# A change to a kernel

A Trainium2 kernel in Tile for eight cores. Each change is traced through the code before it is run; then its result is given, and at the end why.

## The inputs

From the reference program:

~~~python
D_MODEL = 2048
BATCH = 1
SEQ = 256
DEPTH = 2
Q_BLOCK = 128
ROPE_THETA = 500000.0
ROPE_FRACTION_DENOM = 4
NORM_EPS = 1e-6
A_HEADS = 4
A_QK_DIM = 64
A_V_DIM = 128
B_HEADS = 4
B_HEAD_DIM = 128
IDX_HEADS = 8
IDX_DIM = 64
IDX_TOPK_MAX = 256
C_HEADS = 8
C_NOPE_DIM = 128
C_ROPE_DIM = 64
C_QK_DIM = C_NOPE_DIM + C_ROPE_DIM
C_V_DIM = 128
C_KV_RANK = 512
N_BRANCHES = 3
A_OUT = A_HEADS * A_V_DIM
B_OUT = B_HEADS * B_HEAD_DIM
C_OUT = C_HEADS * C_V_DIM
MIX_WIDTH = A_OUT + B_OUT + C_OUT
IN_WIDTHS = (
    A_HEADS * 2 * A_QK_DIM,
    A_HEADS * 2 * A_QK_DIM,
    A_OUT,
    B_HEADS * B_HEAD_DIM,
    B_HEAD_DIM,
    B_HEAD_DIM,
    IDX_HEADS * IDX_DIM,
    IDX_DIM,
    IDX_HEADS,
    C_HEADS * C_QK_DIM,
    C_KV_RANK,
    C_ROPE_DIM,
    N_BRANCHES * D_MODEL,
)
IN_WIDTH = sum(IN_WIDTHS)
D_FF = ((8 * D_MODEL + 3 * 256 - 1) // (3 * 256)) * 256
kernel_name = 'hybrid_gated_diff_dsa_mla_block'
_drawn_inputs = setup_float32
def setup_float32(seed: int = 0) -> dict:
    key = jax.random.key(0)
    ks = jax.random.split(key, 20)
    def nrm(k, shape, scale):
        return jax.random.normal(k, shape, jnp.float32) * scale
    def gain(k, n):
        return 1.0 + 0.02 * jax.random.normal(k, (DEPTH, n), jnp.float32)
    return {
        'x': nrm(ks[0], (BATCH, SEQ, D_MODEL), 1.0),
        'attn_norm': gain(ks[1], D_MODEL),
        'w_in': nrm(ks[2], (DEPTH, D_MODEL, IN_WIDTH), D_MODEL ** -0.5),
        'a_q_norm': gain(ks[3], A_QK_DIM),
        'a_k_norm': gain(ks[4], A_QK_DIM),
        'a_lambda': nrm(ks[5], (DEPTH, 4, A_QK_DIM), 0.1),
        'a_sub_norm': gain(ks[6], A_V_DIM),
        'b_q_norm': gain(ks[7], B_HEAD_DIM),
        'b_k_norm': gain(ks[8], B_HEAD_DIM),
        'idx_k_norm': gain(ks[9], IDX_DIM),
        'c_q_norm': gain(ks[10], C_QK_DIM),
        'c_kv_norm': gain(ks[11], C_KV_RANK),
        'w_kv_b': nrm(ks[12], (DEPTH, C_KV_RANK, C_HEADS * (C_NOPE_DIM + C_V_DIM)), C_KV_RANK ** -0.5),
        'c_k_norm': gain(ks[13], C_QK_DIM),
        'w_branch': nrm(ks[14], (DEPTH, MIX_WIDTH, D_MODEL), MIX_WIDTH ** -0.5),
        'w_out': nrm(ks[15], (DEPTH, D_MODEL, D_MODEL), D_MODEL ** -0.5),
        'ffn_norm': gain(ks[16], D_MODEL),
        'w_gate_up': nrm(ks[17], (DEPTH, D_MODEL, 2 * D_FF), D_MODEL ** -0.5),
        'w_down': nrm(ks[18], (DEPTH, D_FF, D_MODEL), D_FF ** -0.5),
    }
def setup_float32(seed=0):
    import zlib
    import numpy as np
    out = dict(_drawn_inputs(seed))
    spreads = {}
    factors = {'attn_norm': 3.419,
     'a_q_norm': 8.0,
     'a_k_norm': 8.0,
     'a_sub_norm': 7.711,
     'b_q_norm': 8.0,
     'b_k_norm': 8.0,
     'idx_k_norm': 6.831,
     'c_q_norm': 8.0,
     'c_kv_norm': 8.0,
     'c_k_norm': 8.0,
     'ffn_norm': 2.701}
    for name, (base, spread) in spreads.items():
        noise = np.random.default_rng([zlib.crc32(name.encode()), seed]).standard_normal(out[name].shape)
        drawn = base * np.exp(spread * noise) if base else spread * noise
        out[name] = __import__('jax').numpy.asarray(drawn.astype(out[name].dtype))
    for name, factor in factors.items():
        out[name] = (out[name] * factor).astype(out[name].dtype)
    return out
def setup_inputs():
    return {k: jnp.asarray(v).astype(jnp.bfloat16) for k, v in setup_float32(0).items()}
~~~

## The kernel

This version passes the check below. Parts that the changes do not touch are left out, as marked.

~~~python
import math
import ml_dtypes
import numpy as np
import concourse.bass as bass
from concourse import mybir
BF = mybir.dt.bfloat16
F32 = mybir.dt.float32
F16 = mybir.dt.float16
A = mybir.AluOpType
AF = mybir.ActivationFunctionType
AX = mybir.AxisListType
ALL = ("core_a", "core_b", "hbm")
GROUPS = [list(range(8))]
D = 2048
# ... lines 15 to 48 left out
def _tables():
# ... lines 50 to 61 left out
    c2, s2 = _cs(64, 16, pos)
# ... lines 63 to 75 left out
    idb = np.eye(128, dtype=np.float32)
# ... lines 77 to 96 left out
def kernel(tc, ins, outs):
    nc = tc.nc
    pid = nc.sync.partition_id()
# ... lines 100 to 103 left out
    d_f16 = nc.inline_tensor(f16t, name="t_f16")
# ... lines 105 to 108 left out
    dma = nc.sync.dma_start
    from contextlib import ExitStack
    with ExitStack() as es:
        cpool = es.enter_context(tc.sbuf_pool(name="const", bufs=1))
        wpool = es.enter_context(tc.sbuf_pool(name="wts", bufs=NW))
        rpool = es.enter_context(tc.sbuf_pool(name="recv", bufs=1))
        kx = es.enter_context(tc.sbuf_pool(name="wkx", bufs=2))
        phase = ExitStack()
        def open_phase(name):
            return phase.enter_context(tc.sbuf_pool(name=name, bufs=1, reuse_waits="tile"))
        k1 = open_phase("start")
        pp = es.enter_context(tc.psum_pool(name="pp", bufs=1))
        def ps(tag, dt=F32, cols=512):
            return pp.tile([128, cols], dt, name="ps" + tag, tag=tag, bufs={"mm": 2, "sm": 2}.get(tag, 1))
        def mmt():
            return ps("mm")
# ... lines 125 to 130 stand in the diff
        nbf = bft.shape[1]
        tbf = cpool.tile([128, nbf], BF, name="tbf")
# ... lines 133 to 140 stand in the diff
        nc.vector.memset(one1[:], 1.0)
        one32 = cpool.tile([128, 128], F32, name="one32")
        nc.vector.memset(one32[:], 1.0)
        gr = cpool.tile([64, 128], BF, name="gr")
# ... lines 145 to 152 left out
        def wdma(out, in_):
            d = nc.sync.dma_start(out=out, in_=in_)
            if len(hist) >= WFREE:
                tc.add_manual_dep(d.ins, hist[-WD], mybir.DependencyInfo(mybir.DependencyClass.Sync, mybir.DependencyReason.DATA), reason="weight load depth")
            hist.append(d.ins.name)
        def load_rest(l, part, t=None):
# ... lines 159 to 184 left out
        def load_gu(l):
            w = w_gu[l]
            gs, us = [], []
# ... lines 188 to 198 left out
        def load_dn(l):
            t = []
            for q in range(3):
                g = wtile()
                for s in range(2):
                    kb = q * 2 + s
# ... lines 205 to 208 left out
        def load_kvb(l):
            w = cpool.tile([128, 4, 256], BF, name="wkvb")
            wdma(out=w[:], in_=kv(w_kv[l]))
            return w
        W = {}
# ... lines 214 to 248 stand in the diff
        W["kvb", 0] = load_kvb(0)
        xsh = cpool.tile([128, 2, 256], BF, name="xsh")
# ... lines 251 to 257 stand in the diff
            return tcm[:, o:o + n]
        id32, ones = T("id32"), one32[:]
        id16 = tf16[:]
        W["gates", 0] = load_gates(0)
        W["br", 0] = load_cols(w_br[0], None)
        W["out", 0] = load_cols(w_o[0], None)
# ... lines 264 to 270 stand in the diff
        g_t = cpool.tile([128, 3, 2, 256], F16, name="g_t")
        hbuf = rpool.tile([128, 8, 2, 256], F16, name="hbuf")
        st8 = rpool.tile([8, 256], F32, name="st8")
        def tt(eng, o, a, b, op):
            eng.tensor_tensor(out=o, in0=a, in1=b, op=op)
        def rsq(dst, ss, n, rows_, lo=0):
            nc.scalar.activation(dst, ss, AF.Ln, scale=1.0 / n, bias=eps[lo:lo + rows_])
            nc.scalar.activation(dst, dst, AF.Exp, scale=-0.5)
        def xchg(stream, pairs, outs_):
            with tc.collective(replica_groups=GROUPS, shared_outs=outs_, sems=1, stream=stream) as cc:
                (recv,) = cc.sems
                inc = 0
                for dst, src, kw in pairs:
                    inc += cc.remote_dma_broadcast_einops(dst, src, remote_sem=recv, **kw)
                cc.wait_inc(recv, inc, acquire=outs_)
        H = [slice(0, 128), slice(128, 256)]
        hlo_t = rpool.tile([128, 8, 2, 256], F16, name="hlo", tag="rAC")
        h16 = hbuf[:].rearrange("p r j t -> p (r j) t")
        hl16 = hlo_t[:].rearrange("p r j t -> p (r j) t")
# ... lines 290 to 310 stand in the diff
        def late_params():
            gp = smt(BF)
            nc.tensor.transpose(gp[:, 0:64], gr[:], idb[0:64, 0:64])
            nc.vector.tensor_copy(gT[:], gp[:, 0:64])
        def late_params2():
            for j in range(2):
                tp = smt(BF)
                for b in range(2):
                    nc.tensor.transpose(tp[:, H[b]], xsh[:, b, j * 128:(j + 1) * 128], idb)
                nc.scalar.activation(xs[:, j, :], tp[:, 0:256], AF.Copy)
            for l in range(2):
                li = 0.8 - 0.6 * math.exp(-0.3 * l)
                pr = cpool.tile([128, 2, 64], F32, name="lampr")
                lv = load_la(l)[:].rearrange("p (a b d) -> p a b d", a=2, b=2)
                tt(nc.gpsimd, pr[:], lv[:, :, 0, :], lv[:, :, 1, :], A.mult)
                sm = cpool.tile([128, 2], F32, name="lamsm")
                nc.vector.tensor_reduce(out=sm[:], in_=pr[:], axis=AX.X, op=A.add)
                ex = cpool.tile([128, 2], F32, name="lamex")
                nc.scalar.activation(ex[:], sm[:], AF.Exp)
                nl = cpool.tile([128, 1], F32, name=f"nlam{l}")
                tt(nc.vector, nl[:], ex[:, 1:2], ex[:, 0:1], A.subtract)
                nc.vector.tensor_scalar(nl[:], nl[:], 1.0, -li, A.mult, A.add)
                gs_ = cpool.tile([128, 1], F32, name=f"gsub{l}")
                nc.vector.tensor_scalar(gs_[:], G("sub", l), 1.0 - li, 0.0, A.mult, A.add)
                nlam[2 * l], nlam[2 * l + 1] = nl, gs_
        def send_h(h, gname, gl):
            hs = kx.tile([128, 2, 128], F16, name="hs")
            sqx = kx.tile([128, 2, 128], BF, name="sqx")
            for j in range(2):
                nc.scalar.activation(hs[:, j, :], xs[:, j, H[h]], AF.Copy, scale=G(gname, gl, j))
            tt(nc.vector, sqx[:], xs[:, :, H[h]], xs[:, :, H[h]], A.mult)
            sp = smt()
            for j in range(2):
                nc.tensor.matmul(sp[0:1, 0:128], oneb[:, 0:1], sqx[:, j, :], start=(j == 0), stop=(j == 1))
            sps = kx.tile([1, 128], F32, name="sps")
# ... lines 346 to 351 stand in the diff
        class Attn:
            pass
        def wsl(t, a, b):
            return lambda kb: t[:, kb, a:b]
        def attn_proj(l):
            first = l == 0
# ... lines 358 to 376 stand in the diff
                n = t1 - t0
                if j == 0:
# ... lines 379 to 385 stand in the diff
                    nc.vector.tensor_scalar(z[:], z[:], -40.0, 0.0, A.max, A.add)
# ... lines 387 to 393 stand in the diff
            nm = k.tile([128, n], F32, name="nm" + nm_)
            su = k.tile([128, n], F32, name="su" + nm_)
            for i, (a, b) in enumerate(blocks):
                nc.vector.tensor_reduce(out=nm[:, i:i + 1], in_=s[:, a:b], axis=AX.X, op=A.max, negate=True)
            nc.vector.tensor_scalar(nm[:], nm[:], scale, 0.0, A.mult, A.add)
            for i, (a, b) in enumerate(blocks):
                nc.scalar.activation(p[:, a:b], s[:, a:b], AF.Exp, bias=nm[:, i:i + 1], scale=scale, accum_out=su[:, i:i + 1])
# ... lines 401 to 420 stand in the diff
            QT = F32 if first else F16
            SQ = F32 if first else BF
            ET = F32 if first else F16
            one_, blk_ = (ones, T("blk")) if first else (oneb, blkb)
            rA_, rB_, rK_, rQ_, id_ = (T("rotA"), T("rotB"), T("rotK"), T("rotQ"), id32) if first else (rotAb, rotBb, rotKb, rotQb, idb)
            wkvb = W["kvb", l]
            done = set()
            def rope_in(x_, g, cos, sin, us, uc):
                nc.vector.scalar_tensor_tensor(out=us, in0=x_, scalar=g, in1=sin, op0=A.mult, op1=A.mult)
                nc.vector.scalar_tensor_tensor(out=uc, in0=x_, scalar=g, in1=cos, op0=A.mult, op1=A.mult)
            def rope_mm(dst, rot, id_, us, uc):
                nc.tensor.matmul(dst, rot, us, start=True, stop=False)
                nc.tensor.matmul(dst, id_, uc, start=False, stop=True)
# ... lines 434 to 441 stand in the diff
                ys = tl("ys", ET)
                tt(nc.vector, ys[:], S.p0[:, 0:256], rstd[:], A.mult)
                xchg("e1", [(e1[:], ys[:], dict(repeat="R p t -> S p R t"))], [e1[:]])
            def send_q():
                yq = tl("yq", ET)
                tt(nc.vector, yq[:], S.p1[:, 0:256], rstd[:], A.mult)
                xchg("q", [(rq[:], yq[:], dict(rearrange="R p (S t) -> S p R t"))], [rq[:]])
            yA = tl("yA", QT)
            yC = k.tile([128, 2, 256], QT, name="yC", tag="yC")
            def evac_a():
# ... lines 452 to 458 stand in the diff
                for b in range(2):
                    nc.tensor.matmul(rp[:, b:b + 1], rstd[:, H[b]], id32[:, 0:1], start=True, stop=True)
# ... lines 461 to 467 stand in the diff
                for i, (q, kk) in enumerate(parts):
                    nc.tensor.matmul(s[:, 0:128], q[:, 0:128], kk[:, 0:128], start=(i == 0), stop=False)
                nc.tensor.matmul(s[:, 0:128], idb, mkb, start=False, stop=True)
# ... lines 471 to 487 left out
            def chain_A():
                sq, rn = tl("Asq", SQ, tag="A1"), tl("Arn", tag="A1")
                us, uc = tl("Aus", QT, tag="A2"), tl("Auc", QT, tag="A3")
                nc.scalar.activation(sq[:], yA[:], AF.Square)
                rope_in(yA[:], G("A", l), T("cA"), T("sA"), us[:], uc[:])
                ss = ps("P2")
                nc.tensor.matmul(ss[:, 256:512], blk_, sq[:], start=True, stop=True)
                rsq(rn[:], ss[:, 256:512], 64, 128)
                rp = smt()
                rope_mm(rp[:, 0:256], rA_, id_, us[:], uc[:])
                qA = k.tile([64, 256], QT, name="qA", tag="A2")
                kA = k.tile([64, 256], QT, name="kA", tag="A3")
                tt(nc.vector, qA[:], rp[0:64, 0:256], rn[0:64], A.mult)
                tt(nc.vector, kA[:], rp[64:128, 0:256], rn[64:128], A.mult)
# ... lines 502 to 528 stand in the diff
                for kb in range(4):
                    nc.scalar.activation(chi[:, kb, :], e1[:, kb, :], AF.Copy, scale=G("ckv", l, kb))
                if first:
# ... lines 532 to 545 stand in the diff
                nc.vector.tensor_copy(rkc[:], pk[:, 256:258])
                for i in range(n):
# ... lines 548 to 575 stand in the diff
            gq = k.tile([128, 2, 256], F32, name="gq")
            nc.gpsimd.tensor_copy(gq[64:128], tper[64:128, 0:2, :])
# ... lines 578 to 584 stand in the diff
                us2, uc2 = tl("Bus", QT), tl("Buc", QT)
                nc.scalar.activation(sq2[64:128], e1[64:128, 6, :], AF.Square)
                rope_in(e1[:, 6, :], G("K", l), T("cK"), T("sK"), us[:], uc[:])
                nc.scalar.activation(sq[:], e1[:, 4, :], AF.Square)
                pi = ps("P1")
                nc.tensor.matmul(pi[64:128, 256:512], one_[64:128, 64:128], sq2[64:128], start=True, stop=True)
                rope_mm(pi[:, 0:256], rK_, id_, us[:], uc[:])
                rn2, rn = tl("Irn", tag="I1"), tl("Brn", tag="B1")
                rsq(rn2[64:128], pi[64:128, 256:512], 64, 64, lo=64)
                kI = tl("kI", QT, tag="I2")
# ... lines 595 to 601 left out
                pi = ps("P1")
# ... lines 603 to 614 left out
                pt = ps("P1", F16)
# ... lines 616 to 619 left out
            def chain_Bq():
                sq = tl("Qsq", SQ, tag="Q1")
                us, uc = tl("Qus", QT, tag="Q2"), tl("Quc", QT)
# ... lines 623 to 629 left out
                pq = ps("P0")
# ... lines 631 to 636 left out
                nc.scalar.activation(qI[64:128], pq[64:128, 0:256], AF.Copy)
                sel = k.tile([128, 2, 32], F32, name="sel")
                tt(nc.vector, sel[:], pq[:, 384:448].rearrange("p (g t) -> p g t", g=2), T("dm").unsqueeze(1).to_broadcast([128, 2, 32]), A.mult)
                rnq = k.tile([64, 4, 32], F32, name="rnq")
# ... lines 641 to 648 stand in the diff
                for g in range(2):
                    nc.tensor.matmul(pr[:, g * 256:(g + 1) * 256], qI[64:128, g * 128:(g + 1) * 128], kIs[0][64:128], start=True, stop=True)
                nc.scalar.activation(rel[:].rearrange("p g k -> p (g k)"), pr[:], AF.Relu)
                yield
                sc = ps("P0")
                for g in range(2):
                    nc.tensor.matmul(sc[0:32, 0:256], sel[:, g, :], rel[:, g, :], start=(g == 0), stop=(g == 1))
                wrk = k.tile([32, 256], F32, name="wrk")
                tt(nc.vector, wrk[:], sc[0:32, 0:256], tper[0:32, 2, :], A.add)
                m8 = k.tile([32, 8], F32, name="m8", bufs=2)
# ... lines 659 to 672 stand in the diff
                nc.tensor.matmul(sB[:, 0:256], repb[0:32, :], mB[:], start=False, stop=True)
                p = tl("pB", F16)
                softmax(sB, [(0, 256)], p, 128 ** -0.5, k, "B")
                yield
                pt = ps("P0", F16)
                for b in range(2):
                    nc.tensor.transpose(pt[:, H[b]], p[:, H[b]], id16)
                pts = tl("ptsB", F16)
                nc.scalar.activation(pts[:], pt[:, 0:256], AF.Copy)
                yield
# ... lines 683 to 753 stand in the diff
            F = Attn()
            acts = [kf.tile([128, 6, 128], F16, name=f"act{h}") for h in range(2)]
            rd = rpool.tile([128, 2, 8, 256], F16, name="rd", tag="e1")
# ... lines 757 to 780 left out
            def down(h):
                part = kf.tile([128, 2048], F16, name="part", bufs=2)
# ... lines 783 to 800 left out
            def reduce(h):
                pr = smt()
                for R in range(8):
                    nc.tensor.matmul(pr[:, 0:256], id16, rd[:, h, R, :], start=(R == 0), stop=(R == 7 and l == 0))
# ... lines 805 to 810 stand in the diff
                    fo = kx.tile([128, 256], BF, name="fo")
                    nc.vector.tensor_copy(fo[:], pr[:, 0:256])
                    xchg(f"o{h}", [(fin[:, h], fo[:], dict(repeat="R p c -> S p R c"))], [fin[:, h]])
                    nc.sync.dma_start(out=out[0, H[h], :].rearrange("p (r c) -> p r c", r=8), in_=fin[:, h])
            F.reduce = reduce
# ... lines 816 to 842 stand in the diff
        F = ffn(0, kf)
        W["rest", 1] = load_rest(1, 0)
        load_rest(1, 1, W["rest", 1])
# ... lines 846 to 859 left out
        S = attn_proj(1)
# ... lines 861 to 868 left out
        phase.close()
        S.k = open_phase("attn1")
# ... lines 871 to 891 stand in the diff
        fin = rpool.tile([128, 2, 8, 256], BF, name="fin", tag="rAC")
        F = ffn(1, kf)
# ... lines 894 to 901 left out
~~~

## The check

Each version is built for the chip and then run in the instruction-level simulator with its race detector on. The run must end, and the outputs must be finite and agree with the reference within bounds. A version can fail by a data race, a semaphore race, a deadlock, NaN or inf, wrong values, a read of memory that it has not written, or a refusal by the build. The simulator fills memory that was never written with NaN and refuses most reads of bytes that still belong to an earlier tile. Tile gives a tile its slot at its first write; tiles of one tag take their slots in the order in which the code first writes them, while other ready work may be reordered; a deadlock over slots is found when the kernel is built.

## Change 1, to the kernel above

~~~diff
--- before.py
+++ after.py
@@ -125,6 +125,8 @@
         def smt(dt=F32):
             return ps("sm", dt)
         nc.scalar.preload_act_table_set("natural_log_exp_and_others")
+        g0r = cpool.tile([16, 128], BF, name="g0r")
+        dma(out=g0r[:], in_=ins["attn_norm"][0].rearrange("(k p) -> k p", p=128))
         xn = [k1.tile([128, D], BF, name=f"xn{b}") for b in range(2)]
         for b in range(2):
             dma(out=xn[b][:], in_=x[0, b * 128:(b + 1) * 128, :])
@@ -133,8 +135,6 @@
         nc.gpsimd.dma_start(out=tbf[:], in_=d_bf[:, :])
         idb, mkb, repb, oneb, blkb, rotAb, rotBb = (tbf[:, i * 128:(i + 1) * 128] for i in range(7))
         rotKb, rotQb = tbf[:, 896:1024], tbf[:, 1024:1152]
-        g0r = cpool.tile([16, 128], BF, name="g0r")
-        nc.gpsimd.dma_start(out=g0r[:], in_=ins["attn_norm"][0].rearrange("(k p) -> k p", p=128))
         eps = cpool.tile([128, 1], F32, name="eps")
         nc.vector.memset(eps[:], 1e-6)
         one1 = cpool.tile([128, 1], F32, name="one1")
@@ -214,35 +214,37 @@
         W["rest", 0] = load_rest(0, 0)
         rows = {}
         r = 0
-        for l in range(2):
-            def put(name, n, src, c0=0, c1=128, eng=None):
-                nonlocal r
-                if n:
-                    rows[(name, l)] = r
-                    r += n
-                base = rows[(name, l)]
-                cnt = max(n, 1)
-                (eng or nc.gpsimd).dma_start(out=gr[base:base + cnt, c0:c1], in_=src)
-            put("A", 1, ins["a_q_norm"][l:l + 1, :], 0, 64)
-            put("A", 0, ins["a_k_norm"][l:l + 1, :], 64, 128)
-            put("bk", 1, ins["b_k_norm"][l:l + 1, :])
-            put("q0", 2, ins["b_q_norm"][l].rearrange("(s d) -> s d", s=2), 0, 64)
-            rows[("q1", l)] = rows[("q0", l)] + 1
-            put("K", 1, ins["c_k_norm"][l:l + 1, 0:64], 0, 64)
-            put("K", 0, ins["idx_k_norm"][l:l + 1, :], 64, 128)
-            put("cqr", 1, ins["c_q_norm"][l:l + 1, 0:64], 0, 64)
-            put("cqn", 1, ins["c_q_norm"][l:l + 1, 64:192])
-            put("ckn", 1, ins["c_k_norm"][l:l + 1, 64:192])
-            put("ckv", 4, ins["c_kv_norm"][l].rearrange("(k p) -> k p", p=128))
-            put("sub", 1, ins["a_sub_norm"][l:l + 1, :])
-        for l in range(2):
-            put("attn", 2, ins["attn_norm"][l].rearrange("(k p) -> k p", p=128)[bass.ds(pid * 2, 2), :], eng=nc.sync)
-            put("ffn", 2, ins["ffn_norm"][l].rearrange("(k p) -> k p", p=128)[bass.ds(pid * 2, 2), :], eng=nc.sync)
+        def put(name, n, src, c0=0, c1=128, eng=None):
+            nonlocal r
+            if n:
+                rows[name] = (r, n)
+                r += 2 * n
+            base, n = rows[name]
+            dst = gr[base:base + 2 * n, c0:c1]
+            (eng or nc.gpsimd).dma_start(out=dst, in_=src)
+        put("A", 1, ins["a_q_norm"][:, :], 0, 64)
+        put("A", 0, ins["a_k_norm"][:, :], 64, 128)
+        put("bk", 1, ins["b_k_norm"][:, :])
+        put("q", 2, ins["b_q_norm"].rearrange("l (s d) -> (l s) d", s=2), 0, 64)
+        put("K", 1, ins["c_k_norm"][:, 0:64], 0, 64)
+        put("K", 0, ins["idx_k_norm"][:, :], 64, 128)
+        put("ckv", 4, ins["c_kv_norm"].rearrange("l (k p) -> (l k) p", p=128))
+        put("cqr", 1, ins["c_q_norm"][:, 0:64], 0, 64)
+        put("cqn", 1, ins["c_q_norm"][:, 64:192])
+        put("ckn", 1, ins["c_k_norm"][:, 64:192])
+        put("sub", 1, ins["a_sub_norm"][:, :])
+        for nm_ in ("attn", "ffn"):
+            rows[nm_] = (r, 2)
+            r += 4
         assert r <= 64
         tcm = cpool.tile([128, common.shape[1]], F32, name="tcm")
         dma(out=tcm[:], in_=d_common[:, :])
         tf16 = cpool.tile([128, 128], F16, name="tf16")
-        nc.gpsimd.dma_start(out=tf16[:], in_=d_f16[:, :])
+        dma(out=tf16[:], in_=d_f16[:, :])
+        for nm_ in ("attn", "ffn"):
+            b_ = rows[nm_][0]
+            for l in range(2):
+                dma(out=gr[b_ + 2 * l:b_ + 2 * l + 2, :], in_=ins[nm_ + "_norm"][l].rearrange("(k p) -> k p", p=128)[bass.ds(pid * 2, 2), :])
         tper = cpool.tile([128, 3, 256], F32, name="tper")
         dma(out=tper[:], in_=d_per[bass.ds(pid, 1)].rearrange("a p k f -> (a p) k f"))
         load_rest(0, 1, W["rest", 0])
@@ -251,7 +253,7 @@
         dma(out=xsh[:], in_=x[0].rearrange("(b p) f -> p b f", p=128)[:, :, bass.ds(pid * 256, 256)])
         def load_la(l):
             la = cpool.tile([128, 256], BF, name=f"la{l}")
-            nc.gpsimd.dma_start(out=la[:], in_=ins["a_lambda"][l:l + 1].rearrange("a i d -> a (i d)").to_broadcast([128, 256]))
+            dma(out=la[:], in_=ins["a_lambda"][l:l + 1].rearrange("a i d -> a (i d)").to_broadcast([128, 256]))
             return la
         def T(k):
             o, n = off[k]
@@ -264,7 +266,7 @@
         gT = cpool.tile([128, 64], F32, name="gT")
         g0T = cpool.tile([128, 16], F32, name="g0T")
         def G(name, l, i=0, rows_=128, lo=0):
-            c = rows[(name, l)] + i
+            c = rows[name][0] + l * rows[name][1] + i
             return gT[lo:lo + rows_, c:c + 1]
         xs = cpool.tile([128, 2, 256], F32, name="xs")
         rstd = cpool.tile([128, 256], F32, name="rstd")
@@ -290,21 +292,26 @@
         gps = smt(BF)
         nc.tensor.transpose(gps[:, 0:16], g0r[:], idb[0:16, 0:16])
         nc.vector.tensor_copy(g0T[:], gps[:, 0:16])
-        ssn = k1.tile([128, 2], F32, name="ssn")
+        ssn = k1.tile([128, 2, 2], F32, name="ssn")
+        def squares(b):
+            hw = D // 2
+            ja = k1.tile([128, hw], BF, name="ja")
+            jb = k1.tile([128, hw], BF, name="jb")
+            nc.scalar.activation(ja[:], xn[b][:, 0:hw], AF.Square, accum_out=ssn[:, b, 0:1])
+            nc.vector.scalar_tensor_tensor(out=jb[:], in0=xn[b][:, hw:D], scalar=1.0, in1=xn[b][:, hw:D], op0=A.mult, op1=A.mult, accum_out=ssn[:, b, 1:2])
+        squares(0)
         for kb in range(16):
-            tp = ps("sm" if kb % 2 else "mm", BF)
+            tp = ps(("mm", "sm", "P2", "mm", "sm", "P3")[kb % 6], BF)
             for b in range(2):
                 nc.tensor.transpose(tp[:, H[b]], xn[b][:, kb * 128:(kb + 1) * 128], idb)
             nc.scalar.activation(h16[:, kb, :], tp[:, 0:256], AF.Copy, scale=g0T[:, kb:kb + 1])
             nc.vector.scalar_tensor_tensor(out=hl16[:, kb, :], in0=tp[:, 0:256], scalar=g0T[:, kb:kb + 1], in1=h16[:, kb, :], op0=A.mult, op1=A.subtract)
-        junk = k1.tile([128, D], BF, name="junk")
-        nc.scalar.activation(junk[:], xn[0][:], AF.Square, accum_out=ssn[:, 0:1])
-        junk2 = k1.tile([128, D], BF, name="junk2")
-        nc.vector.scalar_tensor_tensor(out=junk2[:], in0=xn[1][:], scalar=1.0, in1=xn[1][:], op0=A.mult, op1=A.mult, accum_out=ssn[:, 1:2])
+        squares(1)
         ssp = smt()
         for b in range(2):
             dg = k1.tile([128, 128], F32, name="dg", bufs=2)
-            nc.vector.tensor_scalar(dg[:], idb, ssn[:, b:b + 1], 0.0, A.mult, A.add)
+            nc.vector.tensor_scalar(dg[:], ones, ssn[:, b, 0:1], ssn[:, b, 1:2], A.mult, A.add)
+            tt(nc.vector, dg[:], dg[:], idb, A.mult)
             nc.tensor.matmul(ssp[:, H[b]], one32[:], dg[:], start=True, stop=True)
         rsq(rstd[:], ssp[:, 0:256], D, 128)
         nlam = [None] * 4
@@ -346,6 +353,7 @@
             nc.vector.tensor_copy(sps[:], sp[0:1, 0:128])
             xchg(f"h{h}", [(hbuf[:, :, :, H[h]], hs[:], dict(repeat="R p j t -> S p R j t")),
                        (st8[:, H[h]], sps[:], dict(repeat="R p t -> S (R p) t"))], [hbuf[:, :, :, H[h]], st8[:, H[h]]])
+        def recv_h(h):
             sg = smt()
             nc.tensor.matmul(sg[:, 0:128], ones[0:8, :], st8[:, H[h]], start=True, stop=True)
             rsq(rstd[:, H[h]], sg[:, 0:128], D, 128)
@@ -358,19 +366,22 @@
             wr, wg = W["rest", l], W["gates", l]
             S = Attn()
             S.p0, S.p1, S.p2, S.p3 = ps("P0"), ps("P1"), ps("P2"), ps("P3")
-            def mm(dst, wf, a, b, hl):
+            S.pcr = mmt()[0:64, 0:256] if first else S.p0[0:64, 256:512]
+            def mm(dst, wf, a, b, hl, part=None):
                 n = 32 if (hl and first) else 16
                 for i in range(n):
+                    if part is not None and i // 16 != part:
+                        continue
                     hh = h16 if i < 16 else hl16
                     nc.tensor.matmul(dst, wf(i % 16), hh[:, i % 16, a:b], start=(i == 0), stop=(i == n - 1))
             S.S = lambda a, b: mm(S.p0[:, a:b], wsl(wr[0], 0, 128), a, b, True)
             S.q = lambda a, b: mm(S.p1[:, a:b], wsl(wr[1], 0, 128), a, b, True)
             S.a = lambda a, b: mm(S.p2[:, a:b], wsl(wr[0], 128, 256), a, b, True)
-            S.cn = lambda a, b: mm(S.p3[:, a:b], wsl(wr[2], 64, 192), a, b, True)
-            S.cr = lambda a, b: mm(S.p0[0:64, 256 + a:256 + b], wsl(wr[2], 0, 64), a, b, True)
+            S.cn = lambda a, b, part=None: mm(S.p3[:, a:b], wsl(wr[2], 64, 192), a, b, True, part)
+            S.cr = lambda a, b, part=None: mm(S.pcr[:, a:b], wsl(wr[2], 0, 64), a, b, True, part)
             def v(b):
                 for kb in range(16):
-                    nc.tensor.matmul(S.p1[:, 256 + b * 128:384 + b * 128], h16[:, kb, H[b]], wr[1][:, kb, 128:256], start=(kb == 0), stop=(kb == 15))
+                    nc.tensor.matmul(S.p3[:, 256 + b * 128:384 + b * 128], h16[:, kb, H[b]], wr[1][:, kb, 128:256], start=(kb == 0), stop=(kb == 15))
             S.v = v
             S.pg = {}
             def gate(b, j, t0, t1):
@@ -379,7 +390,9 @@
                     S.pg[b, t0] = mmt()
                 pg = S.pg[b, t0]
                 mm(pg[:, j * n:(j + 1) * n], wsl(wg[b], j * 128, (j + 1) * 128), t0, t1, False)
-                if j == 1:
+            def gate_out(b, t0, t1):
+                    n = t1 - t0
+                    pg = S.pg[b, t0]
                     z = S.k.tile([128, 2, n], F16, name=f"zg{n}", bufs=2)
                     e = S.k.tile([128, 2, n], F32, name=f"eg{n}", bufs=2)
                     tt(nc.vector, z[:], pg[:, 0:2 * n].rearrange("p (j t) -> p j t", j=2), rstd[:, t0:t1].unsqueeze(1).to_broadcast([128, 2, n]), A.mult)
@@ -387,7 +400,7 @@
                     nc.scalar.activation(e[:], z[:], AF.Exp, scale=-1.0)
                     nc.scalar.activation(e[:], e[:], AF.Ln, bias=one1[:])
                     nc.scalar.activation(g_t[:, b, :, t0:t1], e[:], AF.Exp, scale=-1.0)
-            S.gate = gate
+            S.gate, S.gate_out = gate, gate_out
             return S
         def softmax(s, blocks, p, scale, k, nm_):
             n = len(blocks)
@@ -401,20 +414,9 @@
             nc.vector.reciprocal(su[:], su[:])
             for i, (a, b) in enumerate(blocks):
                 nc.vector.tensor_scalar(p[:, a:b], p[:, a:b], su[:, i:i + 1], 0.0, A.mult, A.add)
-        def rr(chains, fillers, hot=()):
-            chains = list(chains)
-            while chains or fillers:
-                for c in list(chains):
-                    try:
-                        if hot and c in hot:
-                            with tc.high_priority():
-                                next(c)
-                        else:
-                            next(c)
-                    except StopIteration:
-                        chains.remove(c)
-                if fillers:
-                    fillers.pop(0)()
+        def adv(*chains):
+            for c in chains:
+                next(c, None)
         def attn(l, S, pre):
             first = l == 0
             k = S.k
@@ -434,8 +436,9 @@
             e1 = rpool.tile([128, 8, 256], ET, name="e1", tag="e1")
             rq = rpool.tile([128, 8, 32], ET, name="rq")
             rAC = rpool.tile([128, 2, 8, 256], F16, name="rAC", tag="rAC")
-            rA, rC = rAC[:, 0], rAC[:, 1]
-            rB = rpool.tile([128, 4, 256], F16, name="rB")
+            rAB, rC = rAC[:, 0], rAC[:, 1]
+            rA = rpool.tile([128, 8, 32], F16, name="rA")
+            oAB = k.tile([128, 8, 32], F16, name="oAB")
             def tl(name, dt=F32, cols=256, **kw):
                 return k.tile([128, cols], dt, name=name, **kw)
             def send_e1():
@@ -452,7 +455,7 @@
                 tt(nc.vector, yA[:], S.p2[:, 0:256], rstd[:], A.mult)
             def evac_c():
                 tt(nc.vector, yC[:, 0, :], S.p3[:, 0:256], rstd[:], A.mult)
-                tt(nc.vector, yC[0:64, 1, :], S.p0[0:64, 256:512], rstd[0:64], A.mult)
+                tt(nc.vector, yC[0:64, 1, :], S.pcr, rstd[0:64], A.mult)
             vA = k.tile([128, 2, 128], F16, name="vA")
             def evac_v():
                 rp = smt()
@@ -461,7 +464,7 @@
                 rcol = k.tile([128, 2], F32, name="rcol")
                 nc.vector.tensor_copy(rcol[:], rp[:, 0:2])
                 for b in range(2):
-                    nc.scalar.activation(vA[:, b, :], S.p1[:, 256 + b * 128:384 + b * 128], AF.Copy, scale=rcol[:, b:b + 1])
+                    nc.scalar.activation(vA[:, b, :], S.p3[:, 256 + b * 128:384 + b * 128], AF.Copy, scale=rcol[:, b:b + 1])
             def attention(parts, v, scale, dst, tag, nm_):
                 s = ps(tag)
                 np_ = len(parts)
@@ -502,27 +505,39 @@
                 yield
                 oA = tl("oA", F16)
                 yield from attention([(qA[:], kA[:])], vA[:], 64 ** -0.5, oA[:], "P2", "A")
-                xchg("a", [(rA, oA[:], dict(repeat="R p t -> S p R t"))], [rA])
-                done.add("A")
+                xchg("a", [(rA[:], oA[:], dict(rearrange="R p (S t) -> S p R t"))], [rA[:]])
+                yield
+                rAv = rA[:].rearrange("p (h s) t -> p h s t", s=2)
+                dd = k.tile([128, 4, 32], F32, name="dd")
+                nc.vector.scalar_tensor_tensor(out=dd[:], in0=rAv[:, :, 1, :], scalar=nlam[2 * l][:], in1=rAv[:, :, 0, :], op0=A.mult, op1=A.add)
+                sqd = k.tile([128, 128], F32, name="sqd")
+                nc.scalar.activation(sqd[:], dd[:].rearrange("p h t -> p (h t)"), AF.Square)
+                ss = ps("P2")
+                nc.tensor.matmul(ss[:, 0:128], ones, sqd[:], start=True, stop=True)
+                rnd = k.tile([128, 4, 32], F32, name="rnd")
+                rsq(rnd[:].rearrange("p h t -> p (h t)"), ss[:, 0:128], 128, 128)
+                nc.vector.scalar_tensor_tensor(out=oAB[:, 0:4, :], in0=dd[:], scalar=nlam[2 * l + 1][:], in1=rnd[:], op0=A.mult, op1=A.mult)
             krr = k.tile([64, 256], QT, name="krr")
             s2k = k.tile([64, 256], SQ, name="s2k")
-            def chain_C():
-                qCn, qCr = tl("qCn", QT), k.tile([64, 256], QT, name="qCr")
-                kCn, kCr = tl("kCn", QT), k.tile([64, 256], QT, name="kCr")
-                s1, s2 = tl("Csq", SQ, tag="C1"), tl("Csq2", SQ, tag="C2")
-                us, uc = tl("Cus", QT, tag="C3"), tl("Cuc", QT, tag="C4")
+            qCn, qCr = tl("qCn", QT), k.tile([64, 256], QT, name="qCr")
+            kCn, kCr = tl("kCn", QT), k.tile([64, 256], QT, name="kCr")
+            vC = k.tile([128, 2, 128], F16, name="vC")
+            def chain_Cq():
+                s1, s2 = tl("Csq", SQ, tag="Cs"), tl("Csq2", SQ, tag="Cs2")
+                us, uc = tl("Cus", QT, tag="Cu"), tl("Cuc", QT, tag="Cs2")
                 nc.scalar.activation(s1[:], yC[:, 0, :], AF.Square)
                 nc.scalar.activation(s2[0:64], yC[0:64, 1, :], AF.Square)
                 rope_in(yC[0:64, 1, :], G("cqr", l, 0, 64), T("cK")[0:64], T("sK")[0:64], us[0:64], uc[0:64])
                 pc = ps("P3")
                 nc.tensor.matmul(pc[:, 0:256], one_, s1[:], start=True, stop=False)
                 nc.tensor.matmul(pc[:, 0:256], one_[0:64, :], s2[0:64], start=False, stop=True)
-                rn = tl("Crn", tag="C5")
+                rn = tl("Crn", tag="Cs")
                 rsq(rn[:], pc[:, 0:256], 192, 128)
                 rope_mm(pc[0:64, 256:512], rK_[0:64, 0:64], id_[0:64, 0:64], us[0:64], uc[0:64])
                 nc.vector.scalar_tensor_tensor(out=qCn[:], in0=yC[:, 0, :], scalar=G("cqn", l), in1=rn[:], op0=A.mult, op1=A.mult)
                 tt(nc.vector, qCr[:], pc[0:64, 256:512], rn[0:64], A.mult)
                 yield
+            def chain_Ck():
                 sqk = k.tile([128, 4, 256], BF, name="sqk", tag="big2")
                 nc.scalar.activation(sqk[:], e1[:, 0:4, :], AF.Square)
                 chi = k.tile([128, 4, 256], F16, name="chi", tag="chi")
@@ -532,14 +547,14 @@
                     clo = k.tile([128, 4, 256], F16, name="clo", tag="big2")
                     for kb in range(4):
                         nc.vector.scalar_tensor_tensor(out=clo[:, kb, :], in0=e1[:, kb, :], scalar=G("ckv", l, kb), in1=chi[:, kb, :], op0=A.mult, op1=A.subtract)
-                ss = ps("P3")
+                ss = ps("P1")
                 for kb in range(4):
                     nc.tensor.matmul(ss[:, 0:256], oneb, sqk[:, kb, :], start=(kb == 0), stop=(kb == 3))
                 rkv = tl("Crkv", tag="C1")
                 rsq(rkv[:], ss[:, 0:256], 512, 128)
                 yield
                 n = 8 if first else 4
-                pk = ps("P3")
+                pk = ps("P1")
                 for b in range(2):
                     nc.tensor.matmul(pk[:, 256 + b:257 + b], rkv[:, H[b]], id32[:, 0:1], start=True, stop=True)
                 rkc = k.tile([128, 2], F32, name="rkc")
@@ -548,28 +563,26 @@
                     nc.tensor.matmul(pk[:, 0:256], wkvb[:, i % 4, 0:128], (chi if i < 4 else clo)[:, i % 4, :], start=(i == 0), stop=(i == n - 1))
                 kn = tl("kn", QT, tag="C2")
                 tt(nc.vector, kn[:], pk[:, 0:256], rkv[:], A.mult)
-                pv = ps("P3")
+                pv = ps("P1")
                 for b in range(2):
                     for kb in range(4):
                         nc.tensor.matmul(pv[:, H[b]], chi[:, kb, H[b]], wkvb[:, kb, 128:256], start=(kb == 0), stop=(kb == 3))
-                vC = k.tile([128, 2, 128], F16, name="vC")
                 for b in range(2):
                     nc.scalar.activation(vC[:, b, :], pv[:, H[b]], AF.Copy, scale=rkc[:, b:b + 1])
                 yield
                 s1 = tl("Csqk", SQ, tag="C3")
                 nc.scalar.activation(s1[:], kn[:], AF.Square)
-                ss = ps("P3")
+                ss = ps("P1")
                 nc.tensor.matmul(ss[:, 0:256], one_, s1[:], start=True, stop=False)
                 nc.tensor.matmul(ss[:, 0:256], one_[0:64, :], s2k[:], start=False, stop=True)
                 rn = tl("Crnk", tag="C5")
                 rsq(rn[:], ss[:, 0:256], 192, 128)
                 nc.vector.scalar_tensor_tensor(out=kCn[:], in0=kn[:], scalar=G("ckn", l), in1=rn[:], op0=A.mult, op1=A.mult)
                 tt(nc.vector, kCr[:], krr[:], rn[0:64], A.mult)
-                yield
+            def chain_C():
                 oC = tl("oC", F16)
                 yield from attention([(qCn[:], kCn[:]), (qCr[:], kCr[:])], vC[:], 192 ** -0.5, oC[:], "P3", "C")
                 xchg("c", [(rC, oC[:], dict(repeat="R p t -> S p R t"))], [rC])
-                done.add("C")
             kB = k.tile([64, 2, 256], QT, name="kB")
             kIs = []
             vB = k.tile([128, 2, 128], F16, name="vB")
@@ -578,7 +591,7 @@
             for i in range(2):
                 for s_ in range(2):
                     v_ = [t_[0:64, i, :].rearrange("p (h s t) -> p h s t", s=2, t=32)[:, :, s_, :] for t_ in (gq, tper)]
-                    nc.gpsimd.tensor_scalar(v_[0], v_[1], G(f"q{s_}", l, 0, 64), 0.0, A.mult, A.add)
+                    nc.gpsimd.tensor_scalar(v_[0], v_[1], G("q", l, s_, 64), 0.0, A.mult, A.add)
             def chain_Bk():
                 sq, sq2 = tl("Bsq", SQ, tag="B1"), tl("Isq", SQ, tag="I1")
                 us, uc = tl("Ius", QT, tag="I2"), tl("Iuc", QT)
@@ -641,8 +654,6 @@
                 rsq(rnq[:].rearrange("p h t -> p (h t)"), pq[0:64, 256:384], 128, 64)
                 qf = k.tile([64, 2, 4, 32], QT, name="qf")
                 tt(nc.vector, qf[:], pq[0:64, 0:256].rearrange("p (h s t) -> p s h t", s=2, t=32), rnq[:].unsqueeze(1).to_broadcast([64, 2, 4, 32]), A.mult)
-                while "kI" not in done:
-                    yield
                 yield
                 rel = k.tile([128, 2, 256], F32, name="rel", tag="rel")
                 pr = ps("P0")
@@ -659,14 +670,12 @@
                 for it in range(8):
                     nc.vector.max(out=m8[:], in_=wrk[:])
                     nc.vector.match_replace(out=wrk[:], in_to_replace=m8[:], in_values=wrk[:], imm_value=-3.0e38)
-                    if it % 2:
+                    if it % 2 and it < 7:
                         yield
                 nsel = k.tile([32, 256], F32, name="nsel", tag="Q2")
                 nc.vector.tensor_scalar(nsel[:], wrk[:], -2.0e38, NEG, A.is_gt, A.mult)
                 mB = k.tile([32, 256], BF, name="mB")
                 tt(nc.vector, mB[:], nsel[:], tper[0:32, 2, :], A.add)
-                while "Bk" not in done:
-                    yield
                 sB = ps("P0")
                 for s_ in range(2):
                     nc.tensor.matmul(sB[:, 0:256], qf[:, s_].rearrange("p h t -> p (h t)"), kB[:, s_, :], start=(s_ == 0), stop=False)
@@ -683,71 +692,44 @@
                 ob = ps("P0")
                 for b in range(2):
                     nc.tensor.matmul(ob[:, 0:128], vB[:, b, :], pts[:, H[b]], start=(b == 0), stop=(b == 1))
-                oB = k.tile([128, 4, 32], F16, name="oB")
-                nc.scalar.activation(oB[:].rearrange("p h t -> p (h t)"), ob[:, 0:128], AF.Copy)
-                xchg("b", [(rB[:], oB[:], dict(repeat="R p h t -> S p h (R t)"))], [rB[:]])
-            aN = k.tile([128, 4, 256], F16, name="aN")
-            macs = []
+                nc.scalar.activation(oAB[:, 4:8, :].rearrange("p h t -> p (h t)"), ob[:, 0:128], AF.Copy)
+                xchg("b", [(rAB, oAB[:], dict(repeat="R p h t -> S p h (R t)"))], [rAB])
             wbr = W["br", l]
-            def chain_M():
-                while not ("A" in done):
-                    yield
-                yield
-                yield
-                for h in range(2):
-                    rAv = rA.rearrange("p (h s) t -> p h s t", s=2)
-                    dd = k.tile([128, 4, 128], F32, name="dd", tag="yC")
-                    nc.vector.scalar_tensor_tensor(out=dd[:], in0=rAv[:, :, 1, H[h]], scalar=nlam[2 * l][:], in1=rAv[:, :, 0, H[h]], op0=A.mult, op1=A.add)
-                    sqd = k.tile([128, 4, 128], BF, name="sqd")
-                    nc.scalar.activation(sqd[:], dd[:], AF.Square)
-                    ss = smt()
-                    nc.tensor.matmul(ss[:], oneb, sqd[:].rearrange("p h t -> p (h t)"), start=True, stop=True)
-                    rnd = k.tile([128, 4, 128], F32, name="rnd", tag="big2")
-                    rsq(rnd[:].rearrange("p h t -> p (h t)"), ss[:], 128, 128)
-                    nc.vector.scalar_tensor_tensor(out=aN[:, :, H[h]], in0=dd[:], scalar=nlam[2 * l + 1][:], in1=rnd[:], op0=A.mult, op1=A.mult)
-                    yield
-                while not ("C" in done):
-                    yield
-                yield
+            ME = mybir.EngineType
+            with tc.manual_schedule(engines={ME.PE, ME.DVE, ME.Activation}):
+                pre(send_e1, send_q, evac_a, evac_c, evac_v, chain_A(), chain_Bk(), chain_Bq(), chain_Cq(), chain_Ck(), chain_C())
+                rM = rpool.tile([128, 8, 2, 256], F16, name="rM", tag="e1")
+                wo = W["out", l]
                 mac = k.tile([128, 2, 256], F32, name="mac", tag="chi")
-                macs.append(mac)
                 for h in range(2):
                     pb = mmt()
                     for j in range(2):
-                        J = slice(j * 128, (j + 1) * 128)
-                        for i in range(4):
-                            nc.tensor.matmul(pb[:, J], wbr[:, i, J], aN[:, i, H[h]], start=(i == 0), stop=(i == 3))
+                        for i in range(8):
+                            nc.tensor.matmul(pb[:, j * 128:(j + 1) * 128], wbr[:, 8 + i, j * 128:(j + 1) * 128], rC[:, i, H[h]], start=(i == 0), stop=(i == 7))
+                    tt(nc.vector, mac[:, :, H[h]], pb[:, 0:256].rearrange("p (j t) -> p j t", j=2), g_t[:, 2, :, H[h]], A.mult)
+                for h in range(2):
+                    pb = ps(("P0", "P1")[h])
                     for j in range(2):
                         J = slice(j * 128, (j + 1) * 128)
-                        for i in range(8):
-                            nc.tensor.matmul(pb[:, 256 + j * 128:384 + j * 128], wbr[:, 8 + i, J], rC[:, i, H[h]], start=(i == 0), stop=(i == 7))
-                    mt = k.tile([128, 2, 2, 128], F32, name="mt", tag="rel")
-                    tt(nc.vector, mt[:, 0], pb[:, 0:256].rearrange("p (j t) -> p j t", j=2), g_t[:, 0, :, H[h]], A.mult)
-                    tt(nc.vector, mt[:, 1], pb[:, 256:512].rearrange("p (j t) -> p j t", j=2), g_t[:, 2, :, H[h]], A.mult)
-                    tt(nc.vector, mac[:, :, H[h]], mt[:, 0], mt[:, 1], A.add)
-                    yield
-            pre(send_e1, send_q, evac_a, evac_c, evac_v, chain_Bk, chain_Bq, chain_A, chain_C, chain_M)
-            rM = rpool.tile([128, 8, 2, 256], F16, name="rM", tag="e1")
-            wo = W["out", l]
+                        for br in range(2):
+                            for i in range(4):
+                                nc.tensor.matmul(pb[:, br * 256 + j * 128:br * 256 + (j + 1) * 128], wbr[:, br * 4 + i, J], rAB[:, br * 4 + i, H[h]], start=(i == 0), stop=(i == 3))
+                    mg = k.tile([128, 2, 128], F16, name="mg", bufs=2)
+                    mb = k.tile([128, 2, 2, 128], F32, name="mb")
+                    tt(nc.vector, mb[:], pb[:].rearrange("p (b j t) -> p b j t", b=2, j=2), g_t[:, 0:2, :, H[h]], A.mult)
+                    tt(nc.vector, mb[:, 0], mb[:, 0], mac[:, :, H[h]], A.add)
+                    tt(nc.vector, mg[:], mb[:, 0], mb[:, 1], A.add)
+                    xchg(f"m{h}", [(rM[:, :, :, H[h]], mg[:], dict(repeat="R p j t -> S p R j t"))], [rM[:, :, :, H[h]]])
+                rMv = rM[:].rearrange("p r j t -> p (r j) t")
+                for h in range(2):
+                    po = mmt()
+                    for j in range(2):
+                        for kb in range(16):
+                            nc.tensor.matmul(po[:, j * 128:(j + 1) * 128], wo[:, kb, j * 128:(j + 1) * 128], rMv[:, kb, H[h]], start=(kb == 0), stop=(kb == 15))
+                    tt(nc.vector, xs[:, :, H[h]], xs[:, :, H[h]], po[:, 0:256].rearrange("p (j t) -> p j t", j=2), A.add)
+                    send_h(h, "ffn", l)
             for h in range(2):
-                pb = mmt()
-                for j in range(2):
-                    J = slice(j * 128, (j + 1) * 128)
-                    for i in range(4):
-                        nc.tensor.matmul(pb[:, J], wbr[:, 4 + i, J], rB[:, i, H[h]], start=(i == 0), stop=(i == 3))
-                mg = k.tile([128, 2, 128], F16, name="mg", bufs=2)
-                mb = k.tile([128, 2, 128], F32, name="mb")
-                tt(nc.vector, mb[:], pb[:, 0:256].rearrange("p (j t) -> p j t", j=2), g_t[:, 1, :, H[h]], A.mult)
-                tt(nc.vector, mg[:], mb[:], macs[0][:, :, H[h]], A.add)
-                xchg(f"m{h}", [(rM[:, :, :, H[h]], mg[:], dict(repeat="R p j t -> S p R j t"))], [rM[:, :, :, H[h]]])
-            rMv = rM[:].rearrange("p r j t -> p (r j) t")
-            for h in range(2):
-                po = mmt()
-                for j in range(2):
-                    for kb in range(16):
-                        nc.tensor.matmul(po[:, j * 128:(j + 1) * 128], wo[:, kb, j * 128:(j + 1) * 128], rMv[:, kb, H[h]], start=(kb == 0), stop=(kb == 15))
-                tt(nc.vector, xs[:, :, H[h]], xs[:, :, H[h]], po[:, 0:256].rearrange("p (j t) -> p j t", j=2), A.add)
-                send_h(h, "ffn", l)
+                recv_h(h)
         def ffn(l, kf):
             gs, us = W["gu", l]
             wd = W["dn", l]
@@ -805,6 +787,7 @@
                 if l == 0:
                     tt(nc.vector, xs[:, :, H[h]], xs[:, :, H[h]], pr[:, 0:256].rearrange("p (j t) -> p j t", j=2), A.add)
                     send_h(h, "attn", 1)
+                    recv_h(h)
                 else:
                     for j in range(2):
                         nc.tensor.matmul(pr[:, j * 128:(j + 1) * 128], xs[:, j, H[h]], id32, start=False, stop=(j == 1))
@@ -816,27 +799,48 @@
             return F
         S = attn_proj(0)
         S.S(0, 256)
-        late_params()
         phase.close()
         S.k = open_phase("attn0")
         W["gu", 0] = load_gu(0)
         W["dn", 0] = load_dn(0)
-        def pre0(send_e1, send_q, evac_a, evac_c, evac_v, cBk, cBq, cA, cC, cM):
+        def pre0(send_e1, send_q, evac_a, evac_c, evac_v, cA, cBk, cBq, cCq, cCk, cC):
+            R = (0, 256)
             send_e1()
-            S.q(0, 256)
+            S.q(*R)
             send_q()
-            S.a(0, 256)
+            S.a(*R)
+            late_params()
             evac_a()
-            A_, Bk, Bq = cA(), cBk(), cBq()
-            late_params2()
-            S.cn(0, 256)
-            S.cr(0, 256)
-            evac_c()
+            adv(cA, cBk)
+            S.cn(*R, 0)
+            S.cn(*R, 1)
+            adv(cBk, cBq, cA)
             S.v(0)
             S.v(1)
             evac_v()
-            fill = [lambda b=b, j=j: S.gate(b, j, 0, 256) for b in range(3) for j in range(2)]
-            rr([Bk, Bq, A_, cC(), cM()], fill, (Bk, Bq))
+            adv(cBk, cBq, cA)
+            S.cr(*R, 0)
+            adv(cBq, cA, cCk)
+            S.cr(*R, 1)
+            evac_c()
+            late_params2()
+            adv(cBq, cCk)
+            S.gate(0, 0, *R)
+            adv(cBq, cCk, cCq)
+            S.gate(0, 1, *R)
+            adv(cBq, cC)
+            S.gate(1, 0, *R)
+            S.gate_out(0, *R)
+            adv(cA, cC)
+            S.gate(1, 1, *R)
+            adv(cBq, cC)
+            S.gate(2, 0, *R)
+            S.gate_out(1, *R)
+            adv(cBq)
+            S.gate(2, 1, *R)
+            adv(cBq)
+            adv(cA, cBk, cBq, cCq, cCk, cC)
+            S.gate_out(2, *R)
         attn(0, S, pre0)
         phase.close()
         kf = open_phase("ffn0")
@@ -871,21 +875,44 @@
         for b in range(3):
             for j in range(2):
                 S.gate(b, j, 0, 128)
-        def pre1(send_e1, send_q, evac_a, evac_c, evac_v, cBk, cBq, cA, cC, cM):
-            S.S(128, 256)
+            S.gate_out(b, 0, 128)
+        def pre1(send_e1, send_q, evac_a, evac_c, evac_v, cA, cBk, cBq, cCq, cCk, cC):
+            R = (128, 256)
+            S.S(*R)
             send_e1()
-            S.q(128, 256)
+            S.q(*R)
             send_q()
-            S.a(128, 256)
+            S.a(*R)
             evac_a()
-            A_, Bk, Bq = cA(), cBk(), cBq()
-            S.cn(128, 256)
-            S.cr(128, 256)
+            S.cn(*R)
+            S.cr(*R)
             evac_c()
+            adv(cA)
             S.v(1)
             evac_v()
-            fill = [lambda b=b, j=j: S.gate(b, j, 128, 256) for b in range(3) for j in range(2)]
-            rr([Bk, Bq, A_, cC(), cM()], fill, (Bk, Bq))
+            adv(cCq)
+            adv(cA)
+            S.gate(0, 0, *R)
+            adv(cBk, cA)
+            S.gate(0, 1, *R)
+            adv(cBq, cBk, cA)
+            S.gate(1, 0, *R)
+            S.gate_out(0, *R)
+            adv(cBq, cBk)
+            S.gate(1, 1, *R)
+            adv(cBq, cCk)
+            S.gate(2, 0, *R)
+            S.gate_out(1, *R)
+            adv(cBq, cCk)
+            S.gate(2, 1, *R)
+            adv(cBq, cCk)
+            S.gate_out(2, *R)
+            adv(cBq, cC)
+            adv(cA)
+            adv(cBq, cC)
+            adv(cBq, cC)
+            adv(cBq)
+            adv(cA, cBk, cBq, cCq, cCk, cC)
         attn(1, S, pre1)
         phase.close()
         kf = open_phase("ffn1")
~~~

### Trace

1. The diff, hunk by hunk.
 - `g0r` load: moved first, onto `nc.sync`.
 - `put`: one DMA for both layers; `rows[name]` is now `(base, n)`; the attn/ffn rows, `tf16` and `la` move to sync.
 - `G`: column is base + l*n + i.
 - Start: `ssn` is [128,2,2]; `squares` with `ja`/`jb`; transposes go over mm, sm, P2 and P3; `dg` is built from `ones` and `idb`.
 - `send_h` is split, giving `recv_h`.
 - `attn_proj`: `S.pcr` in an mm bank for layer 0, `part`, V moved to `S.p3[:, 256:512]`, `gate_out` split off.
 - `rr` becomes `adv`, and the `done` waits go.
 - `attn`: `rA` is [128,8,32], with `oAB` and `rAB`; chain_C is split in three, with tags Cs, Cs2, Cu and bank P1; chain_M goes; a `manual_schedule` block is added.
 - Layer 0 driver: `late_params()` leaves its place before `attn(0, S, pre0)` and goes into `pre0`.
 - Layer 1 driver: new advance order.

2. Row table. Bases: A 0, bk 2, q 4 (4 rows), K 8, ckv 10 (8 rows), cqr 18, cqn 20, ckn 22, sub 24, attn 26, ffn 30, end 34. The assert `r <= 64` holds. For q, the source `"l (s d) -> (l s) d"` gives row l*2+s, and `G("q", l, s_, 64)` asks for 4 + 2l + s_. For ckv, l*4+kb matches as well. These agree.

3. Sum of squares. `ssn[:, b, 0:1]` holds columns 0 to 1023 from ACT and `ssn[:, b, 1:2]` holds 1024 to 2047 from DVE. `tensor_scalar(dg, ones, s0, s1, mult, add)` gives s0+s1 in every column, and the product with `idb` leaves the diagonal. The one32 matmul then broadcasts it. This is correct. `ones` is defined above, at `id32, ones = T("id32"), one32[:]`.

4. PSUM tags. mm has 2 banks, sm 2, and P0 to P3 one each: 8 banks. In layer 0 `pcr` is first written at `S.cr(*R, 0)` and last read in `evac_c()`. pg[0] comes at gate(0,0) and pg[1] at gate(1,0), before `gate_out(0)`. pg[2] comes at gate(2,0), after `gate_out(0)` has freed one slot. At most two are live.

5. Do the V matmuls in P3 harm `cn`? The Trainium skill's PSUM page says that a first matmul clears the bits of its whole bank and leaves data alone. In layer 0 both parts of `cn` finish before `S.v(0)`, so no accumulation is open and columns 0:256 stay. The split `cr` (i=0..15, then 16..31) has its bank alone, so its bits survive from one part to the other. Both close.

6. Tag Cs2 with one slot: `s2` is written by ACT; `uc` is written by DVE in `rope_in`; the matmul that reads `s2` stands later. Does this lock? DVE waits for that matmul. The matmul needs `s2`, the ones and P3, none of which depends on `uc`. PE's earlier work comes from earlier code. With order kept per engine there is no cycle. `sqk` and `clo` on big2 have the same shape: `clo` waits for the matmul on `sqk`, which needs only P1, `oneb` and `sqk`.

7. Advance counts. chain_Ck has two yields and gets three advances in layer 0 before `cC` starts, and chain_Cq is advanced in the third of those rounds. Hence `kCn`, `kCr`, `vC`, `qCn` and `qCr` are written before `attention` reads them. chain_Bq has 7 printed yields (after `qf`, after `rel`, at it = 1, 3, 5, after softmax, after `pts`), so at least 8 segments against 10 advances. Its inner lines and those of chain_Bk and `attention` are left out in part, so these totals cannot be formed exactly.

8. Exchange shapes. `oA` [128,256] goes out as `"R p (S t) -> S p R t"`, so each core receives 32 tokens of 8 maps. `rA` viewed as (h s) gives `dd` [128,4,32]. `oAB[:, 0:4]` is the normalised A part and `oAB[:, 4:8]` is B. The send gives `rAB` [128,8,256], and `br * 4 + i` indexes both parts. In the chain_A tail `nlam` is needed; in layer 0 `late_params2()` stands before the fifth advance of cA. Whether the tail could run at the fourth depends on left-out yields of `attention`.

9. The moved `late_params()`. It holds `nc.vector.tensor_copy(gT[:], gp[:, 0:64])`, the only printed write of `gT`. `gT = cpool.tile([128, 64], F32, name="gT")` is otherwise only declared and then sliced in `G`. The old driver ran `S.S(0, 256)`, `late_params()`, and then `attn(0, S, pre0)`. The new one runs `S.S(0, 256)`, then `attn(0, S, pre0)`, and `late_params()` runs inside `pre0` after `S.a(*R)`. Which uses of `G` run in `attn` before `pre(...)` is called?
 - `rope_in`, the chains and the `evac_*` functions are definitions or generators; their bodies start later. chain_A's and chain_Bk's first `adv` is after `late_params()`. These close.
 - The `gq` block does not stand inside a generator. `gq = k.tile([128, 2, 256], F32, name="gq")` has the indentation of `def chain_Bk():`, which is the body of `attn`. Its loop issues `nc.gpsimd.tensor_scalar(v_[0], v_[1], G("q", l, s_, 64), 0.0, A.mult, A.add)` at once.

10. That loop by hand for l = 0. First trip i=0, s_=0: column 4+0+0 = 4, operand `gT[0:64, 4:5]`. Then i=0, s_=1: `gT[0:64, 5:6]`. The trips with i=1 read columns 4 and 5 again. All four are traced before `pre(...)`, hence before the `tensor_copy` into `gT`. Could another write cover it? `g0T` is a separate tile and gets only `gps`. The left-out lines before the declaration likely do not name `gT`. The printed code between the declaration and the `attn` call has no other writer.

11. Could scheduling put the copy first? Dependencies follow the traced order: a read traced before a write makes the write wait for the read (WAR), never the read for the write. GpSimd is not in the `manual_schedule` set, but that changes nothing, since no read-after-write edge exists. The `gT` tile also gets its slot only at its first write, so at the read it has no written bytes at all. If the builder let it through, the simulator would hold NaN there, and `gq` would carry it into the q rope.

12. Layer 1: `gT` is already filled, so `gq` there is sound. The `recv_h` calls follow `send_h` in both places and read `st8` after the exchange. `gate_out(b, 0, 128)` follows both j in layer 1's first half.

13. Weighing. The counts of steps 7 and 8 rest partly on left-out lines and show no fault. The `gT` read of steps 9 to 11 holds on every schedule and is met in layer 0, before any attention chain starts. The forecast is a read of memory that was never written: `gT[0:64, 4:5]` in the `gq` loop, because `late_params()` was moved behind it.

Verdict before the run: it reads memory that it has not written, or goes out of bounds (chance of passing: 4 in 100).

### Result

The version read memory that it had not written, or went out of bounds.

~~~text
concourse.bass_interp.WorkerFailure: Worker process crashed during simulation: 3 (exit code 1), 5 (exit code 1), 8 (exit code 1)
Worker 3 raised RuntimeError: Attempt to read data for sbuf tensor gT_186 (id: 27) accessed memory that's uninitialized
(The other workers' errors are in this exception's `raised`, and on stderr.)
~~~

## Trying a fix

Steps 9 to 11 found it: worker 3's uninitialized `gT_186` is the `gT` operand of the `gq` loop in layer 0. Moving the loop to the start of `chain_Bk` puts it after `late_params()` and before `chain_Bq`, while `late_params()` keeps its new place.

~~~diff
--- before.py
+++ after.py
@@ -589,9 +589,9 @@
             gq = k.tile([128, 2, 256], F32, name="gq")
             nc.gpsimd.tensor_copy(gq[64:128], tper[64:128, 0:2, :])
-            for i in range(2):
-                for s_ in range(2):
-                    v_ = [t_[0:64, i, :].rearrange("p (h s t) -> p h s t", s=2, t=32)[:, :, s_, :] for t_ in (gq, tper)]
-                    nc.gpsimd.tensor_scalar(v_[0], v_[1], G("q", l, s_, 64), 0.0, A.mult, A.add)
             def chain_Bk():
+                for i in range(2):
+                    for s_ in range(2):
+                        v_ = [t_[0:64, i, :].rearrange("p (h s t) -> p h s t", s=2, t=32)[:, :, s_, :] for t_ in (gq, tper)]
+                        nc.gpsimd.tensor_scalar(v_[0], v_[1], G("q", l, s_, 64), 0.0, A.mult, A.add)
                 sq, sq2 = tl("Bsq", SQ, tag="B1"), tl("Isq", SQ, tag="I1")
                 us, uc = tl("Ius", QT, tag="I2"), tl("Iuc", QT)
~~~

Both drivers first advance `cBk` before `cBq`, and layer 0 does so after `late_params()`. The Pool reads of `gT` then follow its traced write and wait for it. No tile, slot or PSUM bank is added. The new risk is Pool waiting on DVE inside the manual block, but the copy into `gT` does not depend on `gq`. A second fault in the new exchanges or advance order may still have been hidden by the first. Chance of passing: 82 in 100.

The patched version passed the check.

The pass confirms that the `gq` loop was the read at fault. The patch cures it: the reads now wait for the copy into `gT`, though the patched version was not run on a chip. The lines that read `gq` are left out, so that they all stand behind the moved loop rests on the pass and not on printed code. It gives up the early place of the `gq` multiplies, now traced behind the e1 and q exchanges. Restoring `late_params()` before `attn(0, S, pre0)` would also mend it, but takes back that move of the change.

## Why change 1 failed

A read traced before the write gets no wait on it; the write waits for the read instead. The rule comes from Tile's tracking of dependencies in the code's trace order. Before the change, `late_params()` stood before `attn(0, S, pre0)`, so the write was traced first.

A chip would be harmed too (not run): the Pool multiply would take whatever bytes lay there as the q gains for layer 0.

The trace in hindsight. The forecast was right, and steps 9 to 11 decided it. One side remark in step 1 is false: the attn and ffn rows did not move to sync, since the old `put` calls for them already had `eng=nc.sync`; they only moved behind the `tcm` and `tf16` loads. Step 11 expected NaN to be carried into the q rope if the builder let the read through; the simulator stopped at the read instead. Neither touches the verdict. Recounted: the row bases end at 34; chain_Bq shows seven printed yields (one before `rel`, one after it, three in the `it` loop, one after `softmax`, one after `pts`) against ten advances in `pre0`, the closing `adv` included. Step 7's totals and step 8's doubt on the fourth advance of `cA` rested on left-out lines. The patched version keeps those orders and passed, which settles these doubts for the simulator.

To carry over. When a write of a shared tile moves later in the traced order, for example into a callback, list every read of that tile traced between the old place and the new one, above all reads in a function body beside generator definitions.
